# A change to a kernel

A Trainium2 kernel in raw Bass. Each change is traced through the code before it is run; then its result is given, and at the end why.

## The inputs

From the reference program:

~~~python
D_MODEL = 2048
BATCH = 1
SEQ = 256
DEPTH = 1
D_INNER_A = 3 * D_MODEL // 2
HEAD_DIM_A = 64
N_HEADS_A = D_INNER_A // HEAD_DIM_A
N_GROUPS_A = 8
HEADS_PER_GROUP = N_HEADS_A // N_GROUPS_A
D_STATE_A = 128
CONV_A = 4
CHUNK = 256
CONV_DIM_A = D_INNER_A + 2 * N_GROUPS_A * D_STATE_A
D_S5 = D_MODEL // 2
S5_GROUP = 16
N_GROUPS_S5 = D_S5 // S5_GROUP
S5_STATE = 64
D_FF = 256 * ((8 * D_MODEL // 3 + 255) // 256)
CONV_FFN = 3
EPS = 1e-6
DT_MIN = 1e-3
DT_MAX = 1e-1
EIG_MAX = -1e-4
IN_COLS = D_INNER_A + CONV_DIM_A + N_HEADS_A + D_S5 + 2 * D_MODEL
kernel_name = "hybrid_ssd_s5_gated_convffn"
~~~

The reference program's inputs, by name, type and shape:

~~~text
x: float32 [1, 256, 2048]
norm_mix_w: float32 [1, 2048]
w_in: float32 [1, 2048, 13360]
conv_a_w: float32 [1, 4, 5120]
conv_a_b: float32 [1, 5120]
dt_bias: float32 [1, 48]
a_log: float32 [1, 48]
d_a: float32 [1, 48]
norm_a_w: float32 [1, 3072]
w_proj_a: float32 [1, 3072, 2048]
s5_lam_re: float32 [1, 64, 64]
s5_lam_im: float32 [1, 64, 64]
s5_log_dt: float32 [1, 64]
s5_b_re: float32 [1, 64, 64, 16]
s5_b_im: float32 [1, 64, 64, 16]
s5_c_re: float32 [1, 64, 16, 64]
s5_c_im: float32 [1, 64, 16, 64]
s5_d: float32 [1, 1024]
w_s5_glu: float32 [1, 1024, 4096]
w_out: float32 [1, 2048, 2048]
norm_ffn_w: float32 [1, 2048]
w_up: float32 [1, 2048, 11264]
conv_ffn_w: float32 [1, 3, 11264]
conv_ffn_b: float32 [1, 11264]
w_down: float32 [1, 5632, 2048]
norm_final_w: float32 [2048]
~~~

## The kernel

This version passes the check below. Parts that the changes do not touch are left out, as marked.

~~~python
import math
from contextlib import ExitStack
import numpy as np
import concourse.bass as bass
from concourse import mybir
F32, F32R, I32 = mybir.dt.float32, mybir.dt.float32r, mybir.dt.int32
ALU, ACTF = mybir.AluOpType, mybir.ActivationFunctionType
ds = bass.ds
P = 128
L = 256
D_MODEL, D_INNER, D_S5, D_FF = 2048, 3072, 1024, 5632
HEADS, GROUPS = 48, 8
HPG = HEADS // GROUPS
# ... lines 14 to 16 left out
EPS, EIG_MAX = 1e-6, -1e-4
KT = D_MODEL // P
S5T = 32
RING = 4
UNIT = 4 * 256
# ... lines 22 to 29 stand in the diff
    N_UNITS += _g * _q
    if _n in TOKEN_MAJOR:
        N_CHUNKS += _g // 2
    elif _n in MIXED:
# ... lines 34 to 37 left out
PARM = {}
_at = 0
for _n, _w in (("norm_mix", 16), ("norm_ffn", 16), ("norm_final", 16), ("norm_a", 24), ("d_a", 24),
               ("conv_a_w", 160), ("conv_a_b", 40), ("conv_f_w", 264), ("conv_f_b", 88), ("s5_d", 8)):
# ... lines 42 to 48 stand in the diff
TWO_PI = 6.2831850
class Tally:
    def __init__(self, eng, sem):
        self.eng, self.sem, self.n, self.i, self.per, self.start = eng, sem, 0, None, 0, 0
    def enter(self, i, per, first=0):
        self.i, self.per, self.first, self.start = i, per, first, self.n
    def leave(self, turns):
        assert self.n - self.start == self.per, f"{self.n - self.start} steps in a turn, not {self.per}"
        self.i, self.n = None, self.start + (turns - self.first) * self.per
    def begun(self, ins):
        ins.then_inc(self.sem, 1)
        self.n += 1
    def hold(self, but=0):
        n = self.n - but
        self.eng.wait_ge(self.sem, n if self.i is None else self.i * self.per + (n - self.first * self.per))
# ... lines 64 to 66 left out
def build_program(nc, a, out):
    ctx = ExitStack()
    with ctx:
        base = nc.sbuf_base + -nc.sbuf_base % 64
        room = nc.sbuf_usable_end - base
        K = 1024
        def at(name, shape, dt, off):
            size = 4 * math.prod(shape[1:])
            assert off + size <= room, (name, off, size, room)
            return nc.alloc_sbuf_tensor_at(name, shape, dt, offset=base + off)
        raw = at("raw", [P, RING, UNIT], F32, 0)
        whi = at("whi", [P, RING, UNIT], F32R, 16 * K)
        wlo = at("wlo", [P, RING, UNIT], F32R, 32 * K)
# ... lines 80 to 82 left out
        vn = at("vn", [P, KT, L], F32, 80 * K)
        nw = at("nw", [P, KT, 2 * L], F32R, 80 * K)
        ff = at("ff", [P, 60, 2 * L], F32R, 48 * K)
# ... lines 86 to 134 left out
        C = W + 21 * K
# ... lines 136 to 138 left out
        tsum = at("tsum", [P, 2, L], F32, C + 2048)
# ... lines 140 to 147 left out
        def comes_late(name, i, r):
            return name == "bc" and i == 1 and r in (2, 3)
        parm = at("parm", [P, N_PARM], F32, C + 6208)
        rs = at("rs", [P, L], F32, C + 8832)
# ... lines 152 to 157 stand in the diff
        dtp = at("dtp", [P, 3], F32, C + 10624)
        scr = nc.dram_tensor("decay_rows", (HEADS, ML), F32).ap()
        merged_at = nc.dram_tensor("merged_blocks", (2, 4, 32, 4, 128), F32).ap()
        tokens_at = nc.dram_tensor("token_blocks", (2, 4, 32, 4, 192), F32).ap()
        blocks_at = nc.dram_tensor("up_blocks", (4, 32, 4, 256), F32).ap()
        psum = ctx.enter_context(nc.psum_tensor("psum", [P, 8, 512], F32))
        BU = [psum[:, 4 + r, :].rearrange("p (k n) -> p k n", k=2) for r in range(4)]
        YS5, YS5_LAST = psum[:, 2, 0:L], psum[:, 5, 0:L]
        CB = psum[:, 6, 0:ML]
# ... lines 167 to 174 stand in the diff
        x_in, w_in = [[sem(f"{n}{k}") for k in range(4)] for n in ("x_in", "w_in")]
        parm_in, s5_in, h_in, out_done, scr_w = map(sem, ("parm_in", "s5_in", "h_in", "out_done", "scr_w"))
        dec_in = [sem("dec_in0"), sem("dec_in1")]
        hi_ready, lo_ready, unit_used, hsum_ready, sum_ready = map(
            sem, ("hi_ready", "lo_ready", "unit_used", "hsum_ready", "sum_ready"))
        dve_step, act_step, pool_step, const_ready = map(sem, ("dve_step", "act_step", "pool_step", "const_ready"))
        c_in, parm_rest, b0_in, b_in = map(sem, ("c_in", "parm_rest", "b0_in", "b_in"))
        xsq_sum, xwhi_ready, xwlo_ready, hw_ready, hwhi_ready, hwlo_ready = map(
            sem, ("xsq_sum", "xwhi_ready", "xwlo_ready", "hw_ready", "hwhi_ready", "hwlo_ready"))
        xsq_ready, sq_ready, sqacc_ready, ns_ready, rs_ready, v_ready, vhi_ready, vlo_ready = map(
            sem, ("xsq_ready", "sq_ready", "sqacc_ready", "ns_ready", "rs_ready", "v_ready", "vhi_ready", "vlo_ready"))
        dtp_in, dt_in, dt_exp, dt_row, dt_inv = map(
            sem, ("dtp_in", "dt_in", "dt_exp", "dt_row", "dt_inv"))
        wdt_in, wdt_ready, dts_ready, dt_half, dt_sum, dt_scaled = map(
            sem, ("wdt_in", "wdt_ready", "dts_ready", "dt_half", "dt_sum", "dt_scaled"))
        s5_square, s5_inv, s5p_ready, u_ready, iota_ready, angm_ready = map(
            sem, ("s5_square", "s5_inv", "s5p_ready", "u_ready", "iota_ready", "angm_ready"))
        ubs_ready, rot_free, bu_used, modulus_ready, state_ready, state_in = map(
            sem, ("ubs_ready", "rot_free", "bu_used", "modulus_ready", "state_ready", "state_in"))
        th_ready, sincos, bu_ready, ang_ready, tab_ready, x5_ready, y5_ready, cz_ready, y5_out, y5_gelu, y5_hi, y5_lo = map(
            sem, ("th_ready", "sincos", "bu_ready", "ang_ready", "tab_ready", "x5_ready", "y5_ready", "cz_ready",
                  "y5_out", "y5_gelu", "y5_hi", "y5_lo"))
        tap_ready = sem("tap_ready")
        z_done, conv_done, xbc_done, cb_ready, scan_ready, exp_ready, m_ready, y_ready = map(
            sem, ("z_done", "conv_done", "xbc_done", "cb_ready", "scan_ready", "exp_ready",
                  "m_ready", "y_ready"))
# ... lines 201 to 207 stand in the diff
            sem, ("ysum_ready", "yz_ready", "ysq_ready", "yns_ready", "yrs_ready", "yv_ready", "yhi_ready", "ylo_ready"))
        ga_sig, gb_sig, glu_sig, m_sum, m_hi, m_lo, conv2_done, silu2_done, f_sum, f_hi, f_lo = map(
            sem, ("ga_sig", "gb_sig", "glu_sig", "m_sum", "m_hi", "m_lo", "conv2_done", "silu2_done", "f_sum",
                  "f_hi", "f_lo"))
        up_free, up_turned, cpad4_ready = map(sem, ("up_free", "up_turned", "cpad4_ready"))
        up_written, up_read = map(sem, ("up_written", "up_read"))
        out_free, out_turned, out_added, down_free, down_turned, down_added = map(
            sem, ("out_free", "out_turned", "out_added", "down_free", "down_turned", "down_added"))
        gate_free, proj_free, glu_free, m_turned, m_written, m_read = map(
            sem, ("gate_free", "proj_free", "glu_free", "m_turned", "m_written", "m_read"))
        block = ctx.enter_context(nc.Block())
        def col(name, n):
            return parm[:, ds(n + PARM[name], 1)]
        def group_bank(g):
            if GROUP0["out"] <= g < GROUP0["down"]:
                return 2 + 2 * (g - GROUP0["out"])
            return 2 * (g % 2)
        def sums(g, half):
            b = group_bank(g)
            return psum[:, b:b + 2, half * L:half * L + L]
        def chunk_banks(name, c):
            b = 2 * ((CHUNK0[name] + c) % 2)
            return psum[:, b:b + 2, :]
# ... lines 231 to 234 left out
        def _(sp):
# ... lines 236 to 255 left out
            def up_write(c):
                sp.wait_ge(up_free, c + 1)
                for q in range(4):
                    sp.dma_start(blocks_at[:, :, q, :].rearrange("j p x -> p j x"),
                                 flat[32 * q:32 * q + 32, :, :, :, :].rearrange("p j s t b -> p j (s t b)")
                                 ).then_inc(up_written, 16)
            def up_fetch(c):
                sp.wait_ge(up_written, c * 64 + 64)
                sp.dma_start(quad[:, :, :, :, :].rearrange("p q s t b -> p (q s t b)"),
                             blocks_at.rearrange("j p q x -> (j p) (q x)")).then_inc(up_read, 16)
# ... lines 266 to 290 left out
            for name in list(PHASES)[1:]:
                groups, quads, per = PHASES[name]
                if name == "zx":
                    sp.dma_start(parm[:, KT:], a["parm"][:, KT:]).then_inc(parm_rest, 16)
                    sp.dma_start(craw[:, :, :, :], a["s5_c"]).then_inc(c_in, 16)
                if name == "bc":
                    for j in range(groups * quads):
                        n = UNIT0[name] + j
                        sp.wait_ge(lo_ready, n - RING + 1)
                        sp.dma_start(raw[:, n % RING, :], a["w_bc"][j]).then_inc(w_in[n % RING], 16)
                    continue
                if name == "up":
                    w = a["w_up"].rearrange("(c g q) p (h n) -> c q h p g n", g=2, q=quads, h=2)
                    def up_units(i):
                        for j in range(4 * quads):
                            n, c, q, half = UNIT0[name] + j, j // (2 * quads), j % (2 * quads) // 2, j % 2
                            sp.wait_ge(lo_ready, i * (4 * quads) + (n - RING + 1))
# ... lines 308 to 310 left out
                            if not (isinstance(i, int) and i == 0):
                                if j % 8 == 2:
                                    up_write(i * 2 + (c - 2))
                                if j % 8 == 3:
                                    up_fetch(i * 2 + (c - 2))
                    up_units(0)
                    up_units(1)
                    with sp.Fori(2, groups // 4) as i:
                        up_units(i)
                    continue
                if name in TOKEN_MAJOR:
                    w = a["w_" + name].rearrange("(c g q) p (h n) -> c q h p g n", g=2, q=quads, h=2)
                    for j in range(groups * quads):
                        n, c, q, half = UNIT0[name] + j, j // (2 * quads), j % (2 * quads) // 2, j % 2
                        sp.wait_ge(lo_ready, n - RING + 1)
# ... lines 326 to 331 stand in the diff
                            if j in (6, 11):
                                first_tokens_fetch(j // 11)
                    continue
                if name in MIXED:
                    w = a["w_" + name].rearrange("(c g q) p (h n) -> c q h p g n", g=2, q=quads, h=2)
                    for j in range(groups * quads):
                        n, c, q, half = UNIT0[name] + j, j // (2 * quads), j % (2 * quads) // 2, j % 2
                        sp.wait_ge(lo_ready, n - RING + 1)
                        if c < 3:
                            sp.dma_start(raw[:, n % RING, :].rearrange("p (g n) -> p g n", g=2), w[c, q, half]
                                         ).then_inc(w_in[n % RING], 16)
# ... lines 343 to 352 stand in the diff
                        n = UNIT0[name] + j
                        sp.wait_ge(lo_ready, i * (per * quads) + (n - RING + 1))
                        at_j = 4 + j if name == "u" else j
# ... lines 356 to 358 left out
                        if name == "u" and 2 <= j < 10:
                            if j == 2:
                                sp.wait_ge(const_ready, 3)
                            r, g = (j - 2) // 2, j % 2
# ... lines 363 to 372 stand in the diff
            G = nc.gpsimd
            nc.gpsimd.memset(ones[:, :], 1.0).then_inc(const_ready, 1)
            nc.gpsimd.memset(dtp[:, :], 0.0).then_inc(const_ready, 1)
            nc.gpsimd.memset(bz[:, :, :], 0.0).then_inc(const_ready, 1)
            def load_b(blk):
                for r in range(4):
                    for g in range(2):
                        row = 32 * r + 16 * g
                        pool.dma_start(bz[row:row + 16, :, 64 * g:64 * g + 64],
                                       a["s5_b"][ds(blk * 8 + (2 * r + g), 1), :, :, :]
                                       .rearrange("o c k n -> (o c) k n")).then_inc(b_in, 16)
            def load_decay(g, half):
                rows = scr[ds(g * HPG + half * HALF, HALF), :]
                pool.dma_start(dec[half][:, :, :], rows.rearrange("(o h) n -> o h n", o=1).to_broadcast([P, HALF, ML])
                               ).then_inc(dec_in[half], 16)
# ... lines 388 to 406 left out
            def mul(to, x, y, op=ALU.mult):
                step.done(G.tensor_tensor(to, x, y, op))
# ... lines 409 to 555 left out
            pool.wait_ge(unit_used, UNIT0["out"])
# ... lines 557 to 559 left out
            pool.wait_ge(unit_used, UNIT0["out"] + 4)
            step.done(nc.gpsimd.memset(ident_end[:, :], 0.0))
            nc.gpsimd.affine_select(out=ident_end[:, :], in_=ident_end[:, :], compare_op=ALU.not_equal, fill=1.0,
                                    base=0, pattern=[[-1, P]], channel_multiplier=1).then_inc(ident_ready, 1)
            for n in range(2):
                pool.wait_ge(ns_ready, n + 1)
                if n == 0:
                    pool.wait_ge(glu_free, 8)
# ... lines 568 to 583 stand in the diff
            fn = nc.scalar.activation
            def split_hi(n, ahead=0):
                s = n % RING
                act.wait_ge(w_in[s], ahead * (16 // RING) + 16 * (n // RING + 1))
                if n >= RING:
                    act.wait_ge(unit_used, ahead + (n - RING + 1))
                fn(whi[:, s, :], raw[:, s, :], ACTF.Copy).then_inc(hi_ready, 1)
            def take_hsum(g, end, gi=0, ui=0):
                act.wait_ge(unit_used, ui + end)
                if g:
                    act.wait_ge(sum_ready, gi + g)
                fn(hsum[:, :, :], sums(g, 1), ACTF.Copy).then_inc(hsum_ready, 1)
            def root(count, to, nth, ns=NS):
                fn(rs[:, :], ns, ACTF.Ln, bias=EPS, scale=1.0 / count).then_inc(ns_free, 1)
                act.wait_ge(ns_free, nth)
                fn(rs[:, :], rs[:, :], ACTF.Exp, scale=-0.5).then_inc(to, 1)
# ... lines 600 to 602 left out
            def squares(c):
                act.wait_ge(x_in[c], 16)
                fn(xsq[:, c], xin[:, 4 * c:4 * c + 4, :], ACTF.Square).then_inc(xsq_ready, 1)
            def weighed_hi(k):
                fn(nw[:, k, 0:L], xin[:, k, :], ACTF.Identity, scale=col("norm_mix", k)).then_inc(xwhi_ready, 1)
            act.dma_start(parm[:, 0:KT], a["parm"][:, 0:KT]).then_inc(parm_in, 16)
# ... lines 609 to 611 left out
            for c in range(4):
                act.wait_ge(x_in[c], 16)
                for half, done in ((0, half_hi), (1, hi_ready)):
# ... lines 615 to 618 left out
                    fn(whi[:, c, w], raw[:, c, w], ACTF.Copy).then_inc(done, 1)
# ... lines 620 to 624 left out
            def group_hsum(name, i, r):
                _, per, quads, u0, g0 = phase(name)
                take_hsum(g0 + r, u0 + (r + 1) * quads, i * per, i * (per * quads))
            def normed_hi(c):
                act.wait_ge(v_ready, c + 1)
                fn(act16[:, 4 * c:4 * c + 4, 0:L], xin[:, 4 * c:4 * c + 4, :], ACTF.Copy).then_inc(vhi_ready, 1)
# ... lines 631 to 637 left out
            for r in range(1, 4):
                for j in range(4):
# ... lines 640 to 645 left out
                    if r == 2 and j == 3:
                        act.wait_ge(th_ready, 1)
                        fn(s5p[:, 9, :], s5k[:, 0, :], ACTF.Sin, scale=TWO_PI).then_inc(sincos, 1)
                        fn(s5p[:, 10, :], s5k[:, 0, :], ACTF.Sin, scale=TWO_PI / 2).then_inc(sincos, 1)
# ... lines 650 to 660 left out
            def sines(k, count):
# ... lines 662 to 666 left out
                fn(tab[k][:, 0:2, :], ang[:, 1:2, :].to_broadcast([P, 2, L]), ACTF.Sin, scale=-TWO_PI,
                   bias=TWO_PI / 4).then_inc(tab_ready, 1)
            def group_tap(name, i, r):
                _, per, quads, u0, g0 = phase(name)
# ... lines 671 to 676 left out
                for t in range(2):
# ... lines 678 to 681 left out
                    ins = fn(to.rearrange("p o n -> p (o n)"), cpad[:, t, 3:3 + L], ACTF.Identity,
                             scale=col("conv_a_w", q * 4 + 3), bias=col("conv_a_b", q))
                ins.then_inc(tap_ready, 1)
            def group_silu(name, i, r):
                _, per, quads, u0, g0 = phase(name)
# ... lines 687 to 701 left out
            def late_tap(g):
                act.wait_ge(sum_ready, phase("bc")[4] + g + 1)
                for t in range(2):
                    ins = fn(bc_of(g, t), bc[:, g, t, :], ACTF.Identity,
                             scale=col("conv_a_w", (24 + 2 * g + t) * 4 + 3), bias=col("conv_a_b", 24 + 2 * g + t))
# ... lines 707 to 711 left out
            def mixer_turn(name, i, blk, prev):
                _, per, quads, u0, g0 = phase(name)
                start = prev[0] == "u"
                for r in range(per):
# ... lines 716 to 718 left out
                    last = name == "bc" and i == 1 and r == per - 1
# ... lines 720 to 750 left out
            def gate_turn(i, prev, last=False):
# ... lines 752 to 757 left out
                def tokens(g, k):
                    act.wait_ge(x_read if g > 1 else first_read, 16 * (g - 1) if g > 1 else 16 * g + 16)
                    for hd in range(HPG):
                        a = hd % 2 * 2
                        ins = fn(xtok[:, k, 64 * hd:64 * hd + 64].rearrange("p (a i) -> p a i", a=2),
                                 xraw[g][:, a:a + 2, k, hd // 2, :], ACTF.Identity,
                                 scale=dtt[:, k, g * HPG + hd:g * HPG + hd + 1])
# ... lines 765 to 867 left out
            def squares_of(pair, nth):
                act.wait_ge(sqacc_ready, nth)
                fn(sq[:, :, :], h[:, 2 * pair:2 * pair + 2, :], ACTF.Square).then_inc(sq_ready, 1)
            def out_tail(s):
# ... lines 872 to 875 left out
                if s in after:
# ... lines 877 to 879 left out
                    else:
                        act.wait_ge(sum_ready, GROUP0["out"] + (pair - 5))
# ... lines 882 to 895 left out
            def take_blocks(c, cc):
                act.wait_ge(unit_used, c * 8 + (UNIT0["up"] + 8))
# ... lines 898 to 906 left out
            def ff_hi(c, skip):
                act.wait_ge(f_sum, c + 1)
                fn(ff[:, ds(c * 2 + skip, 2), 0:L], fsum[:, :, 0, :], ACTF.Copy).then_inc(f_hi, 1)
# ... lines 910 to 937 left out
            def up_end(j):
                if j < 8:
                    up_step(j, N_UP - 1, 1, N_UP - 2, KT)
                else:
                    up_step(j - 8, None, 0, N_UP - 1, KT)
            for s in range(88):
                if s < 88 - RING:
                    split_hi(UNIT0["down"] + s + RING)
# ... lines 946 to 948 left out
                if c >= 0 and j < 7:
                    parts = (0, 3, 6, 8, 10, 12, 14, 16)
                    if c and j == 0:
                        act.wait_ge(down_turned, c)
                    quadrants(quad_down, "down", c, parts[j], parts[j + 1], down_free)
# ... lines 954 to 975 stand in the diff
            V = nc.vector
            def split_lo(n, ahead=0):
                s = n % RING
                dve.wait_ge(hi_ready, ahead + (n + 1))
                V.tensor_tensor(wlo[:, s, :], raw[:, s, :], whi[:, s, :], ALU.subtract).then_inc(lo_ready, 1)
            def add_halves(to, g, gi=0):
                dve.wait_ge(hsum_ready, gi + (g + 1))
                V.tensor_tensor(to, sums(g, 0), hsum[:, :, :], ALU.add).then_inc(sum_ready, 1)
            def wide_rs(n):
                return rs[:, :].rearrange("p (o n) -> p o n", o=1).to_broadcast([P, n, L])
# ... lines 986 to 989 left out
            def mul(to, x, y, op=ALU.mult):
                step.done(V.tensor_tensor(to, x, y, op))
# ... lines 992 to 996 left out
            for c in range(4):
                for half, ready, done in ((0, half_hi, half_lo), (1, hi_ready, lo_ready)):
# ... lines 999 to 1002 left out
                    V.tensor_tensor(wlo[:, c, w], raw[:, c, w], whi[:, c, w], ALU.subtract).then_inc(done, 1)
            dve.wait_ge(wdt_in, 64)
            V.tensor_tensor(wdt[:, :, :], wdt[:, :, :], parm[:, 0:KT].rearrange("p (k o) -> p k o", o=1)
                            .to_broadcast([P, KT, 64]), ALU.mult).then_inc(wdt_ready, 1)
# ... lines 1007 to 1029 left out
            def dt_inverse():
                dve.wait_ge(dt_exp, 2)
                step.done(V.tensor_scalar(dtd[0:DT, :], dte[0:DT, :], 2.0, None, ALU.add))
                V.reciprocal(dtd[0:DT, :], dtd[0:DT, :]).then_inc(dt_inv, 1)
            def normed(c):
# ... lines 1035 to 1037 left out
                ins.then_inc(v_ready, 1)
# ... lines 1039 to 1046 left out
            def u_scaled(r):
                dve.wait_ge(sum_ready, u_group(r) + 1)
# ... lines 1049 to 1128 left out
            def conv_pair(to, tile, taps, w, b, ready, tap_done=False, frm=cpad, only=None):
                for k in only or range(taps - (2 if tap_done else 1), -1, -1):
                    off = 3 - (taps - 1) + k
# ... lines 1132 to 1147 left out
            def group_sums(name, i, r):
                _, per, quads, u0, g0 = phase(name)
# ... lines 1150 to 1157 left out
            def group_conv(name, i, r):
                _, per, quads, u0, g0 = phase(name)
# ... lines 1160 to 1204 left out
            def mixer_turn(name, i, blk, prev):
                _, per, quads, u0, g0 = phase(name)
                start = prev[0] == "u"
                for r in range(per):
# ... lines 1209 to 1211 left out
                    last = name == "bc" and i == 1 and r == per - 1
# ... lines 1213 to 1340 left out
            def proj_turn(c):
# ... lines 1342 to 1352 left out
                dve.wait_ge(unit_used, u0 + 12)
                dve.wait_ge(ga_sig, c + 1)
                V.tensor_tensor(gates[:, c, :, :], chunk_banks("proj", c), gates[:, c, :, :], ALU.mult
                                ).then_inc(proj_free, 1)
            for c in range(4):
                proj_turn(c)
            def merge(c):
                val_gate = chunk_banks("glu", c).rearrange("p t (g v n) -> p t g v n", g=2, v=2)
                dve.wait_ge(glu_sig, c + 1)
                V.tensor_tensor(hsum[:, :, :].rearrange("p t (g n) -> p t g n", g=2), val_gate[:, :, :, 0, :],
                                tsum[:, :, :].rearrange("p t (g n) -> p t g n", g=2), ALU.mult).then_inc(glu_free, 1)
# ... lines 1364 to 1395 left out
            def weigh_h(g):
# ... lines 1397 to 1400 left out
                else:
                    dve.wait_ge(sum_ready, GROUP0["out"] + (g - 5))
                for t in range(2):
                    ins = V.tensor_scalar(hw[:, t, :], h[:, ds(g * 2 + t, 1), :].rearrange("p o n -> p (o n)"),
# ... lines 1405 to 1433 stand in the diff
                    dve.wait_ge(added, c)
                V.transpose(to[:, :, :], quad[:, :, :, :, :].rearrange("p s t q b -> p s (t q b)")
                            ).then_inc(turned, 1)
# ... lines 1437 to 1441 left out
            def residual(name, r):
                g = GROUP0[name] + (r - 6)
                hg = h[:, 2 * r:2 * r + 2, :]
                dve.wait_ge(hsum_ready, g + 1)
                mul(hg, hg, hsum[:, :, :], ALU.add)
                V.tensor_tensor(hg, sums(g, 0), hg, ALU.add).then_inc(sum_ready, 1)
# ... lines 1448 to 1525 left out
            def up_end(j):
                if j < 8:
                    up_step(j, N_UP - 1, N_UP - 2, KT)
                else:
                    up_step(j - 8, None, N_UP - 1, KT)
            for s in range(88):
                if s < 88 - RING:
                    split_lo(UNIT0["down"] + s + RING)
                if s < 16:
                    up_end(s)
                c, j = s // 22 - 1, s % 22
                if c >= 0 and j == 7:
                    turn_chunk(c, quad_down, turned_down, down_free, down_turned, down_added)
                    add_chunk(c, turned_down, down_turned, down_added)
# ... lines 1540 to 1558 stand in the diff
            def unit(name, r, q, act, i=0):
                groups, quads, per = PHASES[name]
                n, g = UNIT0[name] + r * quads + q, GROUP0[name] + (r - 6 if name in MIXED else r)
                if name != "u0":
                    pe.wait_ge(lo_ready, i * (per * quads) + (n + 1))
# ... lines 1564 to 1571 stand in the diff
                for k in range(4):
                    row = 4 * q + k
# ... lines 1574 to 1580 stand in the diff
                        return slice(k * L + t * P, k * L + t * P + P)
                    for t in tiles:
                        mm(psum[:, b + t, :], whi[:, s, cols(t)], x, start=first, stop=False)
# ... lines 1584 to 1589 stand in the diff
                if j == 0 and name == "up":
                    if isinstance(i, int):
                        if c == 0:
                            pe.wait_ge(sum_ready, GROUP0["out"] + 1)
                        else:
                            pe.wait_ge(out_free, 3)
                    else:
                        pe.wait_ge(up_free, i * 2 + (c - 1))
                elif j == 0 and name == "down":
                    if c < 2:
                        pe.wait_ge(up_free, N_UP - 1 + c)
                    else:
                        pe.wait_ge(down_free, c - 1)
                elif j == 0 and name == "out" and c == 2:
                    pe.wait_ge(out_free, 1)
                elif j == 0:
                    at_c = CHUNK0[name] + c
                    if at_c < 2:
                        pe.wait_ge(sum_ready, GROUP0["gate"] - 1 + at_c)
# ... lines 1609 to 1626 stand in the diff
                return ins
            pe.wait_ge(const_ready, 1)
            for k in range(17):
                mm(WARM, ones[:, :], ones[:, :], start=True, stop=True)
            for q in range(4):
                unit("u0", 0, q, nw)
            pe.wait_ge(wdt_ready, 1)
            for k in range(KT):
                ins = mm(DTS[64 * (k % 2):64 * (k % 2) + 64], wdt[:, k, :], xin[:, k, :], start=k < 2, stop=k >= KT - 2)
            ins.then_inc(dts_ready, 1)
            unit("u", 0, 0, nw)
# ... lines 1638 to 1664 left out
            def mixer_turn(name, i, blk, prev):
                for r in range(4):
                    for q in range(4):
# ... lines 1668 to 1672 left out
                        if r == 0 and q == (0 if prev is None else 1):
                            s5_drive(blk, prev is None)
                            if prev is not None:
                                pe.wait_ge(sum_ready, prev * 4 + (GROUP0["zx"] + 4))
# ... lines 1677 to 1682 left out
            def group_squares(g):
                pe.wait_ge(ysum_ready, g + 1)
                if g:
                    pe.wait_ge(ns_free, g + 1)
# ... lines 1687 to 1689 left out
            def gate_turn(i, prev):
                def heads(half):
                    pe.wait_ge(m_ready, i * 2 + (half + 1))
# ... lines 1693 to 1701 left out
                def cb(g):
# ... lines 1703 to 1705 left out
                    mm(CB[:, L:ML], b[:, P:L], c[:, P:L], start=True, stop=True).then_inc(cb_ready, 1)
# ... lines 1707 to 1724 left out
                if prev is not None:
                    for j in range(6 if i == 1 else 5, 8):
                        unit_tokens("gate", i, j, act16)
            for i in range(GROUPS):
                gate_turn(i, i - 1 if i else None)
            for c in range(4):
                for j in range(12):
                    if c == 0:
                        pe.wait_ge(ylo_ready, (2 * j + 1) // TPG + 1)
                    unit_tokens("proj", c, j, y_hl)
                    if c == 0 and j == 0:
                        group_squares(GROUPS - 1)
            pe.wait_ge(y5_lo, 1)
# ... lines 1738 to 1768 stand in the diff
                        pe.wait_ge(m_lo, j + 1)
                    unit_tokens("out", c, j, act16)
            for r in (6, 7):
                for q in range(4):
                    unit("out", r, q, act16)
            for c in range(2):
                for j in range(8):
                    if c == 0:
                        pe.wait_ge(hwlo_ready, j + 1)
                    unit_tokens("up", c, j, nw)
                    if c == 0 and j == 7:
                        pe.wait_ge(sqacc_ready, 9)
                        ones_sum([sqacc[:, k, :] for k in range(2)]).then_inc(ns_ready, 1)
            with pe.Fori(1, N_UP // 2) as i:
                for c in range(2):
                    for j in range(8):
                        unit_tokens("up", c, j, nw, i)
            for c in range(3):
                for j in range(22):
# ... lines 1788 to 1811 stand in the diff
    w = w.reshape(rows // 512, 4, P, cols // 256, 256).transpose(3, 0, 2, 1, 4)
    return np.ascontiguousarray(w).reshape(-1, P, UNIT)
def _pairs(x, y, width=P):
    lead = x.shape[:-1]
# ... lines 1816 to 1821 left out
def kernel(**inputs):
# ... lines 1823 to 1827 left out
    z, x, b, c, dt, u, gate = (w_in[:, cut[k]:cut[k + 1]] for k in range(7))
    glu, up = v["w_s5_glu"][0], v["w_up"][0]
# ... lines 1830 to 1861 left out
~~~

## The check

Each version is built for the chip and then run in the instruction-level simulator with its race detector on. The run must end, and the outputs must be finite and agree with the reference within bounds. A version can fail by a data race, a semaphore race, a deadlock, NaN or inf, wrong values, a read of memory that it has not written, or a refusal by the build. The simulator fills memory that was never written with NaN and refuses most reads of bytes that still belong to an earlier tile.

## Change 1, to the kernel above

~~~diff
--- before.py
+++ after.py
@@ -22,8 +22,8 @@
 ML = L + P
 PHASES = {"u0": (1, 4, 1), "u": (3, 4, 3), "zx": (24, 4, 4), "bc": (8, 4, 4), "gate": (16, 4, 2),
           "proj": (8, 6, 2), "glu": (16, 2, 2), "out": (8, 4, 2), "up": (44, 4, 2), "down": (8, 11, 4)}
-TOKEN_MAJOR = ("gate", "proj", "glu", "up")
-MIXED = ("out", "down")
+TOKEN_MAJOR = ("gate", "proj", "glu", "up", "down")
+MIXED = ("out",)
 UNIT0, GROUP0, CHUNK0, N_UNITS, N_ALL, N_CHUNKS = {}, {}, {}, 0, 0, 0
 for _n, (_g, _q, _b) in PHASES.items():
     UNIT0[_n], GROUP0[_n], CHUNK0[_n] = N_UNITS, N_ALL, N_CHUNKS
@@ -42,7 +42,8 @@
     PARM[_n] = _at
     _at += _w
 N_PARM = _at
-PIECES = [(0, 1), (1, 2)] + [(k, k + 2) for k in range(2, KT, 2)]
+PIECES = [(0, 4), (4, 8), (8, 12)]
+LAST_UNITS = 4
 N_UP = PHASES["up"][0] // 2
 LOG2E, LN2_HI, LN2_LO = 1.4426950408889634, 0.693359375, -2.12194440054690583e-4
 MAGIC = 12582912.0
@@ -152,6 +153,11 @@
         sq = at("sq", [P, 2, L], F32, 185 * K)
         sqacc = at("sqacc", [P, 2, L], F32, 187 * K)
         rcol = at("rcol", [P, 2, 1], F32, 184 * K)
+        partial = at("partial", [P, 2, 1], F32, 192 * K)
+        total = at("total", [P, 2, 1], F32, 192 * K + 32)
+        diag = at("diag", [P, 2, P], F32, 189 * K)
+        squared = at("squared", [P, 2, 4 * P], F32, 96 * K)
+        h_tok = at("h_tok", [P, 2, 4 * P], F32, 193 * K - 64)
         ident_end = at("ident_end", [P, P], F32, 184 * K + 64)
         ones = at("ones", [P, P], F32, C + 9856)
         s5k = at("s5k", [P, 2, S5T], F32, C + 10368)
@@ -167,8 +173,8 @@
         YY = [psum[:, 7, 0:L], psum[:, 7, L:2 * L], psum[:, 4, 0:L]]
         NS, GROUP_NS, WARM = psum[:, 7, 0:L], psum[:, 5, 0:L], psum[:, 6, 0:P]
         DTS = psum[:, 4, 0:L]
-        SUM_T, ROOT_T = psum[:, 4:6, 0:1], psum[:, 6, 0:L]
-        LAST = psum[:, 7, 0:L]
+        SUM_T, ROW = psum[:, 4, 0:2].rearrange("p (t o) -> p t o", o=1), [psum[:, b, 0:P] for b in (5, 4)]
+        TURNED = [psum[:, 6 + t, :].rearrange("p (k n) -> p k n", k=4) for t in range(2)]
         DTT = psum[:, 4:7:2, ML:ML + HEADS]
         def sem(name):
             return ctx.enter_context(nc.semaphore(name))
@@ -201,7 +207,9 @@
         half_hi, half_lo = sem("half_hi"), sem("half_lo")
         x_blocks, x_written, x_read, first_written, first_read, xtok_ready, dtt_ready = map(
             sem, ("x_blocks", "x_written", "x_read", "first_written", "first_read", "xtok_ready", "dtt_ready"))
-        ns_free, late_sum, late_h = map(sem, ("ns_free", "late_sum", "late_h"))
+        ns_free, end_sum, h_tok_ready, partial_ready, total_ready = map(
+            sem, ("ns_free", "end_sum", "h_tok_ready", "partial_ready", "total_ready"))
+        diag_ready, turned_ready, v_last = map(sem, ("diag_ready", "turned_ready", "v_last"))
         ident_ready, sum_t_ready, root_ready, inv_ready, row_ready = map(
             sem, ("ident_ready", "sum_t_ready", "root_ready", "inv_ready", "row_ready"))
         ysum_ready, yz_ready, ysq_ready, yns_ready, yrs_ready, yv_ready, yhi_ready, ylo_ready = map(
@@ -326,6 +334,10 @@
                         sp.dma_start(raw[:, n % RING, :].rearrange("p (g n) -> p g n", g=2), w[c, q, half]
                                      ).then_inc(w_in[n % RING], 16)
                         merged_moves(n)
+                        if name == "down" and j in (2, 10):
+                            up_write(N_UP - 2 + j // 8)
+                        if name == "down" and j in (3, 11):
+                            up_fetch(N_UP - 2 + j // 8)
                         if name == "gate":
                             if j in (3, 9):
                                 first_tokens_write(j // 9)
@@ -343,10 +355,6 @@
                         else:
                             sp.dma_start(raw[:, n % RING, :], a["w_" + name][j]).then_inc(w_in[n % RING], 16)
                         merged_moves(n)
-                        if name == "down" and j in (2, 10):
-                            up_write(N_UP - 2 + j // 8)
-                        if name == "down" and j in (3, 11):
-                            up_fetch(N_UP - 2 + j // 8)
                     continue
                 with sp.Fori(0, groups // per) as i:
                     for j in range(per * quads):
@@ -363,10 +371,11 @@
                             row = 32 * r + 16 * g
                             sp.dma_start(bz[row:row + 16, :, 64 * g:64 * g + 64],
                                          a["s5_b"][2 * r + g]).then_inc(b0_in, 16)
-            for c, (k0, k1) in list(enumerate(PIECES))[::2]:
-                sp.wait_ge(v_ready, 4 + c + 1)
-                sp.dma_start(out[:, k0:k1, :], vn[:, k0:k1, :]).then_inc(out_done, 16)
-            sp.wait_ge(out_done, 16 * len(PIECES))
+            for t in range(2):
+                for c, (k0, k1) in enumerate(PIECES):
+                    sp.wait_ge(v_ready, 4 + 3 * t + c + 1)
+                    sp.dma_start(out[:, k0:k1, t * P:t * P + P], vn[:, k0:k1, t * P:t * P + P]).then_inc(out_done, 16)
+            sp.wait_ge(out_done, 128)
         @block.gpsimd
         def _(pool):
             step = Tally(pool, pool_step)
@@ -568,16 +577,13 @@
                 else:
                     pool.wait_ge(up_turned, N_UP)
                 nc.gpsimd.memset(sqacc[:, :, :], 0.0).then_inc(sqacc_ready, 1)
-                with pool.Fori(0, 8 - n) as i:
+                with pool.Fori(0, 8 - 2 * n) as i:
                     pool.wait_ge(sqacc_ready, i + (9 * n + 1))
                     pool.wait_ge(sq_ready, i + (8 * n + 1))
                     nc.gpsimd.tensor_tensor(sqacc[:, :, :], sqacc[:, :, :], sq[:, :, :],
                                             ALU.add).then_inc(sqacc_ready, 1)
-            pool.wait_ge(sqacc_ready, 17)
+            pool.wait_ge(sqacc_ready, 16)
             nc.gpsimd.tensor_tensor(sqacc[:, 0, :], sqacc[:, 0, :], sqacc[:, 1, :], ALU.add).then_inc(sqacc_ready, 1)
-            pool.wait_ge(sqacc_ready, 18)
-            pool.wait_ge(sq_ready, 16)
-            nc.gpsimd.tensor_tensor(sqacc[:, 0, :], sqacc[:, 0, :], sq[:, 0, :], ALU.add).then_inc(sqacc_ready, 1)
         @block.scalar
         def _(act):
             step = Tally(act, act_step)
@@ -954,22 +960,23 @@
                 if c >= 0 and j in (9, 10):
                     act.wait_ge(down_added, c + 1)
                     squares_of(2 * c + j - 9, 9 + 2 * c + j - 8)
-                if s == 76:
-                    take_hsum(GROUP0["down"], UNIT0["down"] + 77)
-                    act.wait_ge(sum_ready, GROUP0["down"] + 1)
-                    squares_of(6, 16)
-            act.wait_ge(sqacc_ready, 17)
-            for n, (t, at_t) in enumerate(((0, slice(0, L)), (1, slice(0, P)), (1, slice(P, L)))):
-                act.wait_ge(late_h, n + 1)
-                fn(sq[:, t, at_t], h[:, KT - 2 + t, at_t], ACTF.Square).then_inc(sq_ready, 1)
-                if t == 0:
-                    fn(tsum[:, 0, 0:1], ones[:, 0:1], ACTF.Sqrt)
-            act.wait_ge(sum_t_ready, 1)
-            fn(rcol[:, :, :], SUM_T, ACTF.Sqrt, bias=EPS, scale=1.0 / D_MODEL).then_inc(root_ready, 1)
-            for c, (k0, k1) in list(enumerate(PIECES))[1::2]:
-                act.wait_ge(v_ready, 4 + c + 1)
-                act.dma_start(out[:, k0:k1, :], vn[:, k0:k1, :]).then_inc(out_done, 16)
-            act.wait_ge(out_done, 16 * len(PIECES))
+            act.wait_ge(partial_ready, 1)
+            fn(tsum[:, 0, 0:1], ones[:, 0:1], ACTF.Sqrt)
+            for t in range(2):
+                act.wait_ge(end_sum, t + 1)
+                fn(squared[:, t, :], chunk_banks("down", 3)[:, t, :], ACTF.Square, accum_out=total[:, t, :]
+                   ).then_inc(total_ready, 1)
+                act.wait_ge(total_ready, t + 1)
+                fn(rcol[:, t, :], total[:, t, :], ACTF.Sqrt, bias=partial[:, t, :], scale=1.0 / D_MODEL
+                   ).then_inc(root_ready, 1)
+                act.wait_ge(turned_ready, t + 1)
+                for k in range(4):
+                    ins = fn(vn[:, KT - 4 + k, t * P:t * P + P], TURNED[t][:, k, :], ACTF.Identity,
+                             scale=col("norm_final", KT - 4 + k))
+                ins.then_inc(v_last, 1)
+                act.wait_ge(v_last, t + 1)
+                act.dma_start(out[:, KT - 4:KT, t * P:t * P + P], vn[:, KT - 4:KT, t * P:t * P + P]).then_inc(out_done, 16)
+            act.wait_ge(out_done, 128)
         @block.vector
         def _(dve):
             step = Tally(dve, dve_step)
@@ -1405,29 +1412,13 @@
                                           col("norm_ffn", g * 2 + t), None, ALU.mult)
                 ins.then_inc(hw_ready, 1)
             def weigh_out(g):
-                if g < 6:
-                    dve.wait_ge(down_added, g // 2 + 1)
-                else:
-                    dve.wait_ge(sum_ready, GROUP0["down"] + (g - 5))
+                dve.wait_ge(down_added, g // 2 + 1)
                 for k in (2 * g, 2 * g + 1):
                     step.begun(V.tensor_scalar(vn[:, k, :], h[:, k, :], col("norm_final", k), None, ALU.mult))
             def weighed_h_lo(g):
                 dve.wait_ge(hwhi_ready, g + 1)
                 to = nw[:, ds(g * 2, 2), :]
                 V.tensor_tensor(to[:, :, L:2 * L], hw[:, :, :], to[:, :, 0:L], ALU.subtract).then_inc(hwlo_ready, 1)
-            def late_adds(t):
-                g, k = GROUP0["down"] + 1, KT - 2 + t
-                dve.wait_ge(late_sum, t + 1)
-                mul(h[:, k, :], sums(g, 0)[:, t, :], h[:, k, :], ALU.add)
-                if t == 0:
-                    V.tensor_tensor(h[:, k, :], sums(g, 1)[:, t, :], h[:, k, :], ALU.add).then_inc(late_h, 1)
-                else:
-                    mul(h[:, k, :], sums(g, 1)[:, t, :], h[:, k, :], ALU.add)
-                    dve.wait_ge(late_sum, 3)
-                    for half in (slice(0, P), slice(P, L)):
-                        V.tensor_tensor(h[:, k, half], LAST[:, half], h[:, k, half], ALU.add).then_inc(late_h, 1)
-                dve.wait_ge(late_h, 2 * t + 1)
-                step.begun(V.tensor_scalar(vn[:, k, :], h[:, k, :], col("norm_final", k), None, ALU.mult))
             def turn_chunk(c, quad, to, free, turned, added):
                 dve.wait_ge(free, c + 1)
                 if c:
@@ -1540,19 +1531,22 @@
                 if c >= 0 and j == 8:
                     weigh_out(2 * c)
                     weigh_out(2 * c + 1)
-                if s == 76:
-                    residual("down", 6)
-                if s == 77:
-                    weigh_out(6)
-            late_adds(0)
-            late_adds(1)
-            dve.wait_ge(root_ready, 1)
-            V.reciprocal(rcol[:, :, :], rcol[:, :, :]).then_inc(inv_ready, 1)
+            dve.wait_ge(sum_t_ready, 1)
+            V.tensor_scalar(partial[:, :, :], SUM_T, 1.0 / D_MODEL, EPS, ALU.mult, ALU.add).then_inc(partial_ready, 1)
             step.hold()
-            dve.wait_ge(row_ready, 1)
-            for k0, k1 in PIECES:
-                row = ROOT_T.rearrange("p (o n) -> p o n", o=1).to_broadcast([P, k1 - k0, L])
-                V.tensor_tensor(vn[:, k0:k1, :], vn[:, k0:k1, :], row, ALU.mult).then_inc(v_ready, 1)
+            for t in range(2):
+                half = slice(t * P, t * P + P)
+                dve.wait_ge(end_sum, t + 1)
+                V.tensor_copy(h_tok[:, t, :], chunk_banks("down", 3)[:, t, :]).then_inc(h_tok_ready, 1)
+                dve.wait_ge(root_ready, t + 1)
+                V.reciprocal(rcol[:, t, :], rcol[:, t, :]).then_inc(inv_ready, 1)
+                dve.wait_ge(inv_ready, t + 1)
+                dve.wait_ge(ident_ready, 1)
+                V.tensor_scalar(diag[:, t, :], ident_end[:, :], rcol[:, t, :], None, ALU.mult).then_inc(diag_ready, 1)
+                dve.wait_ge(row_ready, t + 1)
+                for k0, k1 in PIECES:
+                    row = ROW[t].rearrange("p (o n) -> p o n", o=1).to_broadcast([P, k1 - k0, P])
+                    V.tensor_tensor(vn[:, k0:k1, half], vn[:, k0:k1, half], row, ALU.mult).then_inc(v_ready, 1)
         @block.tensor
         def _(pe):
             mm = nc.tensor.matmul
@@ -1564,8 +1558,6 @@
                 if q == 0 and name == "out":
                     if r == 6:
                         pe.wait_ge(out_free, 2)
-                elif q == 0 and name == "down":
-                    pe.wait_ge(down_free, r - 4)
                 elif q == 0 and g + (i * per if isinstance(i, int) else 0) >= 2:
                     pe.wait_ge(sum_ready, i * per + (g - 1))
                 s, b = n % RING, group_bank(g)
@@ -1574,7 +1566,7 @@
                     if name == "u0":
                         pe.wait_ge(xwlo_ready, row + 1)
                         pe.wait_ge(half_lo if k < 2 else lo_ready, n + 1)
-                    x = act[:, row + (KT if name == "down" and row >= KT else 0), :]
+                    x = act[:, row, :]
                     first, last = q == 0 and k == 0, q == quads - 1 and k == 3
                     tiles = range(2)
                     def cols(t):
@@ -1584,6 +1576,19 @@
                     for t in tiles:
                         ins = mm(psum[:, b + t, L:2 * L], wlo[:, s, cols(t)], x[:, 0:L], start=False, stop=last)
                 ins.then_inc(unit_used, 1)
+            def token_products(name, c, j, act, tokens, first, last):
+                n = UNIT0[name] + c * (2 * PHASES[name][1]) + j
+                banks = chunk_banks(name, c)
+                high, low = (w[:, n % RING, :].rearrange("p (g k n) -> p k g n", g=2, k=2) for w in (whi, wlo))
+                for k in range(2):
+                    row = 2 * j + k
+                    row += KT if name == "down" and row >= KT else 0
+                    for t in tokens:
+                        x_hi, x_lo = (act[:, row, off + t * P:off + t * P + P] for off in (0, L))
+                        mm(banks[:, t, :], x_hi, high[:, k], start=first and k == 0, stop=False)
+                        mm(banks[:, t, :], x_hi, low[:, k], start=False, stop=False)
+                        ins = mm(banks[:, t, :], x_lo, high[:, k], start=False, stop=last and k == 1)
+                return ins
             def unit_tokens(name, c, j, act, i=0):
                 n = UNIT0[name] + c * (2 * PHASES[name][1]) + j
                 pe.wait_ge(lo_ready, i * 16 + (n + 1))
@@ -1609,18 +1614,8 @@
                     for before, free in (("gate", gate_free), ("proj", proj_free), ("glu", glu_free)):
                         if CHUNK0[before] <= at_c - 2 < CHUNK0[before] + PHASES[before][0] // 2:
                             pe.wait_ge(free, at_c - 2 - CHUNK0[before] + 1)
-                banks = chunk_banks(name, c)
-                last = j == 2 * PHASES[name][1] - 1
-                high, low = (w[:, n % RING, :].rearrange("p (g k n) -> p k g n", g=2, k=2) for w in (whi, wlo))
-                for k in range(2):
-                    row = 2 * j + k
-                    row += KT if name == "down" and row >= KT else 0
-                    for t in range(2):
-                        x_hi, x_lo = (act[:, row, off + t * P:off + t * P + P] for off in (0, L))
-                        mm(banks[:, t, :], x_hi, high[:, k], start=j == 0 and k == 0, stop=False)
-                        mm(banks[:, t, :], x_hi, low[:, k], start=False, stop=False)
-                        ins = mm(banks[:, t, :], x_lo, high[:, k], start=False, stop=last and k == 1)
-                ins.then_inc(unit_used, 1)
+                token_products(name, c, j, act, range(2), j == 0, j == 2 * PHASES[name][1] - 1
+                               ).then_inc(unit_used, 1)
             def ones_sum(parts, ns=NS):
                 for k, x in enumerate(parts):
                     ins = mm(ns, ones[:, :], x, start=k == 0, stop=k == len(parts) - 1)
@@ -1738,31 +1733,6 @@
             for c in range(8):
                 for j in range(4):
                     unit_tokens("glu", c, j, yb_hl)
-            def late_tile(t):
-                _, quads, per = PHASES["down"]
-                b = group_bank(GROUP0["down"] + 1) + t
-                for q in (quads - 2, quads - 1):
-                    n = UNIT0["down"] + (2 * per - 1) * quads + q
-                    s = n % RING
-                    if t == 0:
-                        pe.wait_ge(lo_ready, n + 1)
-                    for k in range(4):
-                        x, w = ff[:, 4 * q + k + KT, :], slice(k * L + t * P, k * L + t * P + P)
-                        end = q == quads - 1 and k == 3
-                        if t == 0:
-                            mm(psum[:, b, :], whi[:, s, w], x, start=False, stop=False)
-                        else:
-                            mm(psum[:, b, L:2 * L], whi[:, s, w], x[:, L:2 * L], start=False, stop=False)
-                        ins = mm(psum[:, b, L:2 * L], wlo[:, s, w], x[:, 0:L], start=False, stop=end)
-                ins.then_inc(late_sum, 1)
-                if t == 1:
-                    for q in (quads - 2, quads - 1):
-                        s = (UNIT0["down"] + (2 * per - 1) * quads + q) % RING
-                        for k in range(4):
-                            x, w = ff[:, 4 * q + k + KT, 0:L], slice(k * L + P, k * L + 2 * P)
-                            ins = mm(LAST, whi[:, s, w], x, start=q == quads - 2 and k == 0,
-                                     stop=q == quads - 1 and k == 3)
-                    ins.then_inc(late_sum, 1)
             for c in range(3):
                 for j in range(8):
                     if c == 0:
@@ -1788,24 +1758,38 @@
                     if c == 0:
                         pe.wait_ge(f_lo, j + 1)
                     unit_tokens("down", c, j, ff)
-            for r in (6, 7):
-                for q in range(11 if r == 6 else 9):
-                    unit("down", r, q, ff)
-            late_tile(0)
-            late_tile(1)
-            pe.wait_ge(sqacc_ready, 19)
+            pe.wait_ge(ident_ready, 1)
+            for j in range(22 - LAST_UNITS):
+                unit_tokens("down", 3, j, ff)
+                if j == 0:
+                    for t in range(2):
+                        for k in range(4):
+                            mm(chunk_banks("down", 3)[:, t, k * P:k * P + P], h[:, KT - 4 + k, t * P:t * P + P],
+                               ident_end[:, :], start=False, stop=False)
+            pe.wait_ge(sqacc_ready, 17)
             for t in range(2):
-                mm(SUM_T[:, t, :], sqacc[:, 0, t * P:t * P + P], ones[:, 0:1], start=True, stop=False)
-            for t in range(2):
-                pe.wait_ge(sq_ready, 17 + t)
-                ins = mm(SUM_T[:, t, :], sq[:, 1, t * P:t * P + P], ones[:, 0:1], start=False, stop=True)
+                ins = mm(SUM_T[:, t, :], sqacc[:, 0, t * P:t * P + P], ones[:, 0:1], start=True, stop=True)
             ins.then_inc(sum_t_ready, 1)
-            pe.wait_ge(ident_ready, 1)
-            pe.wait_ge(inv_ready, 1)
-            for t in range(2):
-                ins = nc.tensor.transpose(ROOT_T[:, t * P:t * P + P], rcol[:, t, :].to_broadcast([P, P]),
-                                          ident_end[:, :])
-            ins.then_inc(row_ready, 1)
+            def last_tokens(t, js):
+                for j in js:
+                    if t == 0:
+                        pe.wait_ge(lo_ready, UNIT0["down"] + 66 + j + 1)
+                    ins = token_products("down", 3, j, ff, (t,), False, j == 21)
+                if j == 21:
+                    ins.then_inc(end_sum, 1)
+            def scaled_back(t):
+                pe.wait_ge(inv_ready, t + 1)
+                nc.tensor.transpose(ROW[t], rcol[:, t, :].to_broadcast([P, P]), ident_end[:, :]).then_inc(row_ready, 1)
+                pe.wait_ge(diag_ready, t + 1)
+                pe.wait_ge(h_tok_ready, t + 1)
+                for k in range(4):
+                    ins = mm(TURNED[t][:, k, :], h_tok[:, t, k * P:k * P + P], diag[:, t, :], start=True, stop=True)
+                ins.then_inc(turned_ready, 1)
+            last_tokens(0, range(18, 22))
+            last_tokens(1, range(18, 20))
+            scaled_back(0)
+            last_tokens(1, range(20, 22))
+            scaled_back(1)
     return nc
 def _units(w):
     rows, cols = w.shape
~~~

### Trace

1. Hunks in order.
- `down` moves from MIXED to TOKEN_MAJOR.
- `PIECES` becomes rows 0-4, 4-8, 8-12; `LAST_UNITS` = 4.
- New SBUF names `partial`, `total`, `diag`, `squared`, `h_tok`.
- PSUM: `SUM_T` in bank 4 columns 0-1, `ROW` in banks 5 and 4, `TURNED` in banks 6 and 7.
- Semaphores: `late_sum` and `late_h` go, seven come.
- SP: `up_write`/`up_fetch` for `down` move to the token-major branch (two hunks).
- SP: six half-row stores, `out_done` 128.
- Pool: second loop 6 trips, one fold.
- ACT tail: Square with `accum_out`, Sqrt, four scaled copies, a store, per token half.
- DVE: `weigh_out` simplified, `late_adds` removed.
- DVE tail: `partial`, `h_tok` copy, reciprocal, `diag`, row scaling.
- PE: two `down` branches leave `unit`; `token_products` is split out of `unit_tokens`.
- PE: `late_tile` removed.
- PE tail: chunk 3 token-major, residual through `ident_end`, `last_tokens`, `scaled_back`.

2. Weights and banks of chunk 3. SP now loads j = 66..87 by `w[c, q, half]`, the view that `high, low` expect as `p (g k n)`. `CHUNK0["down"]` is set before `down` adds its own count, so it is unchanged. Its value depends on lines left out, but `chunk_banks` yields banks 0-1 or 2-3, and chunk 3 shares its pair with chunk 1. At j = 0, `pe.wait_ge(down_free, c - 1)` asks for 2, which fits one increment per evacuated chunk; the body of `quadrants` is left out.

3. Ring counts, with U = `UNIT0["down"]`. Does `unit_used` fall short, since `last_tokens` never increments it? PE counts units 0..65, then j = 0..17 of chunk 3, giving U+84. The last `split_hi` is at s = 83, n = U+87, and waits for `n - RING + 1` = U+84, which is reached. Units 84..87 sit in slots of their own, four units in a ring of four, and nothing refills them. `last_tokens(0, ...)` waits on `lo_ready` U+85..U+88; DVE's last `split_lo(U+87)` gives U+88.

4. Square sums. Pool n = 0: memset 1, eight adds, 9. n = 1: memset 10, six adds, 16; the fold waits for 16 and gives 17, the value PE waits for. ACT's `squares_of` runs pairs 0..5 with nth 10..15, and `sq_ready` goes 9..14. Pool trip i = 5 waits for `sqacc_ready` 15 and `sq_ready` 14. The last square is issued at s = 76, and PE needs 17 only after unit 83, so no cycle forms.

5. Residual matmuls. `h[:, 12+k, tokens]` is the stationary operand and `ident_end` the moving one, so the output is [token, feature] in columns `k*P..k*P+P` of bank t. Unit j = 0 has written all 512 columns of both banks with `start=True` first, so `start=False` adds. `pe.wait_ge(ident_ready, 1)` stands before the loop. Rows 12-15 of `h` come from `residual("out", ...)`; `weigh_h` waits on `sum_ready`, and PE waited on `hwlo_ready` up to 8 after it.

6. `SUM_T`. Two single matmuls write bank 4, columns 0 and 1, each `start=True, stop=True`. The second clears bits and not data, and nothing accumulates later. DVE reads after `sum_t_ready` 1. `ROW[1]` overwrites bank 4 only after `inv_ready` 2, which follows `root_ready`, which follows ACT's `act.wait_ge(partial_ready, 1)`. The read has finished by then.

7. The readers of the finished chunk bank, t = 0. PE ends unit j = 21 with `ins.then_inc(end_sum, 1)`.
ACT: `act.wait_ge(end_sum, t + 1)`, then `fn(squared[:, t, :], chunk_banks("down", 3)[:, t, :], ACTF.Square, accum_out=...)`.
DVE: `dve.wait_ge(end_sum, t + 1)`, then `V.tensor_copy(h_tok[:, t, :], chunk_banks("down", 3)[:, t, :])`.
Both read the same bank, all 128 partitions, all 512 columns. Does anything put one behind the other? Before its read ACT waits on `partial_ready` and `end_sum`. `partial_ready` comes from a DVE instruction ahead of the copy and says nothing about the copy. DVE waits on `sum_t_ready`, its own `step.hold()` and `end_sum`. `total_ready` is waited on by ACT alone, `h_tok_ready` by PE alone, and DVE's `root_ready` wait stands after the copy. One increment releases both engines, which are idle at that point. The Trainium skill, page "PSUM — Partial Sum Buffer", states that two engines on one bank and quadrant at once raise a collision, a ScalarE read with a VectorE read included. The unchanged code chains such reads: `add_halves` waits on `hsum_ready` before touching the bank that `take_hsum` read. Here the chain is missing, and this is a bank conflict.

8. The same place, t = 1. ACT's second Square follows `turned_ready` 1, `v_last` 1 and `end_sum` 2. DVE's second copy follows `row_ready` 1 and `end_sum` 2. No semaphore links the two, so the second bank carries the same unordered pair.

9. Tail liveness. PE order: tokens 0 (`end_sum` 1), tokens 1 for j = 18, 19 (j ends at 19, no increment), `scaled_back(0)`, j = 20, 21 (`end_sum` 2), `scaled_back(1)`. `scaled_back(0)` needs `inv_ready`, `diag_ready` and `h_tok_ready` at 1. All three depend on `end_sum` 1 and `root_ready` 1 only, and DVE issues them before its `row_ready` wait. ACT waits on `turned_ready` 1 before `end_sum` 2, which is PE's order too. Every wait can be met.

10. Other bank pairs. While ACT reads bank 6 and DVE reads bank 5, PE writes the second chunk bank, then banks 4 and 7. These are all distinct. Each `TURNED` matmul is a closed group on its own 128 columns.

11. Values. `partial` = sum/2048 + EPS over rows 0-11; Sqrt adds `total`/2048 through the bias, read after `partial_ready`. ACT waits on `total_ready` before using its own accumulator output. `h_tok.T @ diag` gives [feature, token] times the inverse root, and ACT applies `norm_final` for rows 12-15. `weigh_out` g = 0..5 covers rows 0-11, and `step.hold()` precedes the scaling. Whether `accum_out` starts from zero, the Trainium skill does not say.

12. Stores. `v_ready` goes 5..10 and SP waits for `4 + 3t + c + 1` = 5..10. Six SP stores and two ACT stores give 8 × 16 = 128. ACT's store waits on `v_last`, attached to the last of its four copies.

13. Space. `squared` covers 96-100 KiB, which is `ff` rows 24-25; `down` skips rows 16-31 by `row += KT`, and `vn` ends at 96 KiB. `diag` at 189-190 KiB begins where `sqacc` ends. `partial` and `total` take 8 bytes each, below `h_tok` at 197568..201664. The neighbours of these three are declared in lines left out.

14. Weighing. Counts, liveness and values close on the printed lines. The fault that stays is the ScalarE Square and the VectorE copy reading one PSUM bank behind the same `end_sum` value. It is unordered on every schedule, is met first at t = 0 and again at t = 1. The remaining doubt is whether the detector reports a read against a read. The forecast is a data race of the bank-conflict kind.

Verdict before the run: it fails with a data race (chance of passing: 17 in 100).

### Result

The version failed with a data race.

~~~text
PsumBankConflict: PSUM bank conflict (core 0): Activation READ(psum) and the earlier DVE READ(psum) both use PSUM bank 0, partitions 0-31, and nothing orders them: the earlier instruction is DVE instruction #1665 and engine Activation is only synchronized with DVE instructions through #1664.
Prior Instruction I-7715 : DVE TensorCopy wait:S[end_sum]>=1 out=[dt.float32@h_tok_143_set:[[1024, 128], [1, 512]]] in=[dt.float32@psum_set:[[4096, 128], [1, 512]]]  update:S[h_tok_ready]++1
Current Instruction I-4511 : ACT Activation wait:S[end_sum]>=1 out=[dt.float32@squared_142_set:[[1024, 128], [1, 512]], dt.float32@total_140_set:[[2, 128], [1, 1]]] in=[dt.float32@psum_set:[[4096, 128], [1, 512]], 0, 1, 0] func=ActivationFunctionType.Square  update:S[total_ready]++1
~~~

## Trying a fix

Step 7 found this fault: DVE TensorCopy I-7715 and ACT Square I-4511 both read bank 0 after `end_sum` >= 1, and ACT is synchronized with DVE only through #1664, short of copy #1665. A `total_ready` wait before the copy orders both halves, covering step 8 too.

~~~diff
--- before.py
+++ after.py
@@ -1538,4 +1538,5 @@
                 half = slice(t * P, t * P + P)
                 dve.wait_ge(end_sum, t + 1)
+                dve.wait_ge(total_ready, t + 1)
                 V.tensor_copy(h_tok[:, t, :], chunk_banks("down", 3)[:, t, :]).then_inc(h_tok_ready, 1)
                 dve.wait_ge(root_ready, t + 1)
~~~

The Square itself raises `total_ready`, so each copy follows the finished read of its bank. No cycle forms: the first Square needs only `partial_ready` and `end_sum`; the second needs `turned_ready` 1, which the first copy, reciprocal and `diag` feed, and `end_sum` 2. No count or space changes. A hidden overlap of the new SBUF tiles with undisplayed ones, or a wrong value, remains the main risk. Chance of passing: 85 in 100.

The patched version passed the check.

The pass confirms that `dve.wait_ge(total_ready, t + 1)` cures the fault for both token halves, though the patched version was not run on a chip. No fault showed behind it, so the forecast's fear of an overlap or a wrong value did not come true. It gives up the overlap of copy and Square on one bank. An ACT wait on `h_tok_ready` before the Square would also order the pair (not run).

## Why change 1 failed

The rule stands in the Trainium skill, page "PSUM — Partial Sum Buffer": two engines must not access one bank and quadrant at once, a read against a read included. The unchanged `add_halves` keeps it by `dve.wait_ge(hsum_ready, gi + (g + 1))`. By that page a run on the chip would go wrong if the reads overlap: a collision error and mostly wrong read data (not run).

The trace in hindsight. Steps 7 and 8 decided it and hold. Step 9 is inexact in "All three depend on `end_sum` 1 and `root_ready` 1 only": `diag_ready` also stands behind `dve.wait_ge(ident_ready, 1)`, and DVE passes `dve.wait_ge(sum_t_ready, 1)` before all three; PE has by then passed its own `ident_ready` wait and raised `sum_t_ready`, so the step's conclusion stands. The message settles step 2's open bank choice, banks 0-1, and step 14's doubt: the detector reports a read against a read. The patched version keeps the counts and `accum_out` lines, so its pass settles steps 3, 4, 11 and 12 for the simulator only. Steps 2, 5 and 13 rested on left-out lines: the `CHUNK0` value and `quadrants`, the call sites of `residual` and `weigh_h`, the SBUF neighbours.

To carry over. Where a change lets two engines access one PSUM bank in the same 32-partition quadrant, a read against a read included, check that a chain of waits puts one access after the completion of the other, or, for a read against a read, move both accesses to one engine.
